# A change to a kernel

A Trainium2 kernel in raw Bass. Each change is traced through the code before it is run; then its result is given, and at the end why.

## The inputs

From the reference program:

~~~python
D_MODEL = 1024
BATCH = 1
SEQ = 256
DEPTH = 1
CHUNK = 64
PLE_DIM = 256
HEAD_DIM = 64
SWA_HEADS = 8
SWA_KV_HEADS = 2
SWA_GROUP = SWA_HEADS // SWA_KV_HEADS
WINDOW = 128
SWA_BLOCK = WINDOW
FOX_HEADS = 8
FOX_BLOCK = 128
D_FF = 4 * D_MODEL
N_BRANCH = 2
RMS_EPS = 1e-6
SWA_Q = SWA_HEADS * HEAD_DIM
SWA_KV = SWA_KV_HEADS * HEAD_DIM
FOX_W = FOX_HEADS * HEAD_DIM
GATE_W = N_BRANCH * D_MODEL
SPLIT_POINTS = tuple(np.cumsum([SWA_Q, SWA_KV, SWA_KV, FOX_W, FOX_W, FOX_W, FOX_HEADS]).tolist())
D_IN = SPLIT_POINTS[-1] + GATE_W
N_HEADS_A = 8
HEAD_DIM_A = 64
ROT_DIM = HEAD_DIM_A // 4
ROPE_THETA = 500000.0
N_HEADS_IDX = 8
HEAD_DIM_IDX = 64
TOPK_MAX = 256
Q_BLOCK = 128
N_HEADS_R = 4
HEAD_DIM_RK = 128
HEAD_DIM_RV = 256
RET_CHUNK = 128
RET_THETA = 10000.0
D_FF_2 = 2816
NORM_EPS = 1e-6
NEG = -1e30
D_IN_2 = sum(SPLIT_SIZES)
_drawn_inputs = setup_inputs
def setup_inputs(seed=0):
    out = dict(first_inputs(seed))
    for name, value in second_inputs(seed + 1).items():
        if name != "x":
            out[name + "_2"] = value
    return out
def setup_inputs(seed=0):
    import zlib
    import numpy as np
    out = dict(_drawn_inputs(seed))
    spreads = {}
    factors = {'g_mix': 6.805,
     'swa_sinks': 8.0,
     'g_mlp': 3.138,
     'g_ple': 132.809,
     'g_final': 2.716,
     'b_ada_2': 4.975,
     'norm1_w_2': 8.0,
     'gn_w_2': 8.0,
     'norm2_w_2': 8.0,
     'final_norm_w_2': 24.104}
    for name, (base, spread) in spreads.items():
        noise = np.random.default_rng([zlib.crc32(name.encode()), seed]).standard_normal(out[name].shape)
        drawn = base * np.exp(spread * noise) if base else spread * noise
        out[name] = __import__('jax').numpy.asarray(drawn.astype(out[name].dtype))
    for name, factor in factors.items():
        out[name] = (out[name] * factor).astype(out[name].dtype)
    return out
~~~

## The kernel

This version passes the check below. Parts that the changes do not touch are left out, as marked.

~~~python
from contextlib import ExitStack
import numpy as np
import concourse.bass as bass
from concourse import mybir
P = 128
F32 = mybir.dt.float32
F32R = mybir.dt.float32r
BF16 = mybir.dt.bfloat16
ALU = mybir.AluOpType
ACT = mybir.ActivationFunctionType
AX = mybir.AxisListType
SEQ = 256
TILES = SEQ // P
D = 1024
KT = D // P
HD = 64
# ... lines 17 to 22 stand in the diff
D_FF_2 = 2816
R_HEADS = 4
R_DK = 128
R_DV = 256
TOPK = 64
KEYS = P + SEQ
TILE_KEYS = [(0, P), (P, KEYS)]
RAW = 8
SPLIT = 4
AHEAD = 3
FFN_RAW = 6
FFN_AHEAD = 2
SQUARE = [(half, kp) for k0 in (0, 2) for half in (0, 1) for kp in (k0, k0 + 1)]
V_GMIX, V_GMLP, V_GPLE, V_NORM1, V_NORM2, V_GN, V_BADA, V_C = 0, 8, 16, 24, 32, 40, 48, 96
V_ROWS = 104
C_IDENT = 0
C_SWA = 128
C_CAUSAL = C_SWA + KEYS
C_UPPER = C_CAUSAL + KEYS
C_COS_A = C_UPPER + P
C_SIN_A = C_COS_A + 16
C_COS_R = C_SIN_A + 16
C_SIN_R = C_COS_R + P
C_COLS = C_SIN_R + P
def constants():
    q = np.arange(P)[:, None]
    c = np.zeros((P, C_COLS), np.float32)
    c[:, C_IDENT:C_IDENT + P] = np.eye(P)
    for t, (k0, k1) in enumerate(TILE_KEYS):
        k = np.arange(k1 - k0)[None, :]
        a = q + t * P
        chunk = a // 64 - k // 64
        c[:, C_SWA + k0:C_SWA + k1] = np.where((chunk >= 0) & (chunk <= 2), np.abs(a - k), FAR)
        c[:, C_CAUSAL + k0:C_CAUSAL + k1] = np.where(k <= a, 0.0, BIG)
# ... lines 57 to 90 left out
def build(nc, x, p, g_mix, w_in, b_forget, swa_sinks, w_br_swa, w_br_fox, w_mix_out, g_mlp, w_ff1, w_ff2,
# ... lines 92 to 165 left out
    for u in range(U_FN, U_FN + FFN_RAW):
        assert st.previous(u) <= u - FFN_RAW
    assert U_FFL % RAW == 0 and 12 % SPLIT == 0
    with ExitStack() as ctx:
        def sb(name, shape, dt=F32):
            return ctx.enter_context(nc.sbuf_tensor(name, shape, dt))
        sems = {}
        def sem(name):
            if name not in sems:
                sems[name] = ctx.enter_context(nc.semaphore(name))
            return sems[name]
        raw = sb("raw", [P, RAW, 2, 512])
        w_hi = sb("w_hi", [P, SPLIT, 2, 512], F32R)
        w_lo = sb("w_lo", [P, SPLIT, 2, 512], F32R)
        xT_hi = sb("xT_hi", [P, KT, SEQ], F32R)
        xT_lo = sb("xT_lo", [P, KT, SEQ], F32R)
        sT_hi = sb("sT_hi", [P, KT, SEQ], F32R)
        sT_lo = sb("sT_lo", [P, KT, SEQ], F32R)
        h = sb("h", [P, TILES, D])
        nat = sb("nat", [P, 2, TILES, 512])
        junk = sb("junk", [P, 512], BF16)
        cst = sb("cst", [P, C_COLS])
        zero_r = sb("zero_r", [P, P], F32R)
        identr = sb("identr", [P, P], F32R)
        slope_id = sb("slope_id", [P, HEADS, P], F32R)
        rstd_id = sb("rstd_id", [P, TILES, P])
# ... lines 192 to 203 stand in the diff
        ident = cst[:, C_IDENT:C_IDENT + P]
        causal = cst[:, C_CAUSAL:C_CAUSAL + KEYS]
        upper = cst[:, C_UPPER:C_UPPER + P]
# ... lines 207 to 213 stand in the diff
        sq = sm(28).rearrange("p (k i t) -> p k i t", i=2, t=2)
        nr8 = sm(2)
        neg_half = sm(8).rearrange("p (k t) -> p k t", t=2)
        half_rstd = sm(4).rearrange("p (k t) -> p k t", t=2)
        sink = sm(8)
        nsink = sm(8)
        bf = sm(8)
        rmin = sm(48).rearrange("p (n t) -> p n t", t=2)
        psum_e = sm(48).rearrange("p (n t) -> p n t", t=2)
        rden = sm(48).rearrange("p (n t) -> p n t", t=2)
# ... lines 224 to 230 stand in the diff
        ada_col = sm(32)
        iw = sm(16).rearrange("p (t n) -> p t n", t=2)
        top8 = sm(16).rearrange("p (t n) -> p t n", t=2)
        gate_a1 = sm(8)
        gate_a2 = sm(8)
        bns = sm(48).rearrange("p (r t s) -> p r t s", r=4, t=2)
        mv = sm(16).rearrange("p (r t s) -> p r t s", r=4, t=2)
        gvar = sm(8).rearrange("p (r t) -> p r t", r=4)
        grstd = sm(8).rearrange("p (r t) -> p r t", r=4)
        gshift = sm(8).rearrange("p (r t) -> p r t", r=4)
        def z(c0, *dims):
            n = int(np.prod(dims))
            assert c0 + n <= Z.shape[1]
            v = Z[:, c0:c0 + n]
            if len(dims) == 2:
                v = v.rearrange("p (a b) -> p a b", a=dims[0])
            if len(dims) == 3:
                v = v.rearrange("p (a b c) -> p a b c", a=dims[0], b=dims[1])
            return v
        prob = z(0, 2, KEYS)
        probT = z(768, 2, KEYS)
# ... lines 252 to 286 left out
        B = ctx.enter_context(nc.psum_tensor("B", [P, 8, 512], F32))
# ... lines 288 to 293 left out
        def _(sp):
# ... lines 295 to 300 left out
            sp.dma_start(cst[:, C_IDENT:C_IDENT + P], consts[:, C_IDENT:C_IDENT + P]).then_inc(sem("ident_in"), 16)
# ... lines 302 to 306 left out
            sp.dma_start(cst[:, P:], consts[:, P:]).then_inc(sem("consts_in"), 16)
# ... lines 308 to 390 left out
        def _(act):
            done = [0]
            def split_hi(u, n, landed_at, used_at):
# ... lines 394 to 396 left out
                nc.scalar.activation(w_hi[:, u % SPLIT, :, 0:n], raw[:, st.slot[u], :, 0:n], ACT.Copy).then_inc(hi_done, 1)
# ... lines 398 to 402 left out
            def wide_hi(banks, dst, kt0, scale=None, bias=None):
                for i, b in enumerate(banks):
                    act.wait_ge(sem("wt_done"), wt[0] + 1)
                    for kk in range(2):
                        kt = kt0 + 2 * i + kk
                        src = B[:, b, kk * SEQ:(kk + 1) * SEQ]
                        if scale is None:
                            if kk == 0:
                                last = nc.scalar.activation(dst[:, kt:kt + 2, :], B[:, b, :].rearrange("p (k n) -> p k n", k=2), ACT.Copy)
                        elif bias is None:
                            last = nc.scalar.activation(dst[:, kt, :], src, ACT.Copy, scale=vec[:, scale + kt:scale + kt + 1])
                        else:
                            last = nc.scalar.activation(dst[:, kt, :], src, ACT.Identity, scale=scale[:, kt:kt + 1], bias=bias[:, kt:kt + 1])
# ... lines 416 to 418 left out
            def squares(k, half, ready, count, src=None, tiles=range(TILES)):
                src = h if src is None else src
                for t in tiles:
# ... lines 422 to 425 left out
                    nc.scalar.activation(junk[:, :], src[:, t, 512 * half:512 * half + 512], ACT.Square, scale=D ** -0.5,
                                         accum_out=sq[:, k, half, t:t + 1]).then_inc(sem("squares"), 1)
                    squared_so_far[0] += 1
            def head_exp(n, swa):
# ... lines 430 to 432 left out
                for t, (k0, k1) in enumerate(TILE_KEYS):
                    last = nc.scalar.activation(prob[:, n % 2, k0:k1], B[:, 4 + n % 2, k0:k1], ACT.Exp, scale=-1.0,
# ... lines 435 to 437 left out
                last.then_inc(sem("exp_done"), 1)
            def head_pt(n):
# ... lines 440 to 442 left out
                nc.scalar.activation(probT[:, n % 2, :], B[:, 6, 0:KEYS], ACT.Copy).then_inc(sem("pt_copied"), 1)
            def head_out_hi(m, kt):
                act.wait_ge(sem("pv_done"), 2 * m + 2)
                nc.scalar.activation(sT_hi[:, kt, :], B[:, 7, (m % 2) * SEQ:(m % 2 + 1) * SEQ], ACT.Copy).then_inc(sem("aT_hi"), 1)
            def to_nat(k, t, src, scale, dst=None):
                return nc.scalar.activation(nat[:, k % 2, t, 0:512] if dst is None else dst, src, ACT.Copy, scale=scale)
            act.dma_start(vrows[0:8, :], g_mix[0].rearrange("(k p) -> k p", p=P)).then_inc(sem("g_mix_in"), 16)
            act.wait_ge(sem("vec_T"), 1)
            nc.scalar.activation(vec[:, 0:8], B[:, 7, 0:8], ACT.Copy).then_inc(sem("vec_done"), 1)
# ... lines 452 to 461 left out
            nc.scalar.activation(vec[:, 8:], B[:, 7, 8:V_ROWS], ACT.Copy).then_inc(sem("vec_done"), 1)
            act.wait_ge(units_used, 4)
            for t in range(TILES):
# ... lines 465 to 469 left out
                last = to_nat(0, t, B[:, t, 2 * P:2 * P + 8], r, fz[:, t, :])
            last.then_inc(sem("evac"), 1)
            for c in range(1, 5):
                split_to(4 * c + 3 + AHEAD)
                act.wait_ge(units_used, 4 * c + 4)
                if 2 <= c < 4:
                    act.wait_ge(sem("natT_bank"), 2 * c - 3)
                for t in range(TILES):
                    bank = B[:, 2 * (c % 2) + t, :]
                    r = rstd[:, 0, t:t + 1]
                    if c == 4:
                        last = to_nat(c, t, bank, r, vb[:, t, :])
                    else:
                        last = to_nat(c, t, bank, nr8[:, t:t + 1] if c < 3 else r)
                last.then_inc(sem("evac"), 1)
                if c == 1:
                    act.wait_ge(sem("f_logit"), 1)
                    nc.scalar.activation(fa, fz, ACT.Abs).then_inc(sem("f_act"), 1)
                    act.wait_ge(sem("f_act"), 1)
                    nc.scalar.activation(fa, fa, ACT.Exp, scale=-1.0).then_inc(sem("f_act"), 1)
                    act.wait_ge(sem("f_act"), 2)
# ... lines 491 to 498 stand in the diff
                if n < 16 and n % 4 == 3:
                    c = 5 + n // 4
                    act.wait_ge(units_used, u + 1)
                    for t in range(TILES):
                        g = n // 4
                        last = nc.scalar.activation(gates[:, t, g // 2, 512 * (g % 2):512 * (g % 2) + 512], B[:, 2 * (c % 2) + t, :],
                                                    ACT.Tanh, scale=half_rstd[:, 0, t:t + 1])
                    last.then_inc(sem("evac"), 1)
                if n < 16:
                    head_exp(n, n < HEADS)
                if 0 <= n - 2 < 16:
                    head_pt(n - 2)
                if 4 <= n < 20 and n % 2 == 0:
                    head_out_hi(n // 2 - 2, n // 2 - 2)
            split_to(U_MO + 1)
            wide_hi((2, 3), xT_hi, 0)
            split_to(U_MO + 1 + AHEAD)
            wide_hi((0, 1), xT_hi, 4)
            split_to(U_MO + 6 + AHEAD)
            wide_hi((2, 3), sT_hi, 0, V_GMLP)
            split_to(U_MO + 7 + AHEAD)
            nc.scalar.activation(ctmp, vec[:, V_C:V_C + 8], ACT.Tanh, scale=0.5).then_inc(sem("c_tanh"), 1)
# ... lines 521 to 525 left out
            def relu2(j_done):
                for t in range(TILES):
                    nc.scalar.activation(nat[:, 0, t, :], B[:, t, :], ACT.Relu, scale=rstd[:, 1, t:t + 1]).then_inc(sem("relu"), 1)
# ... lines 529 to 531 left out
            def hidden_hi(banks=(0, 1)):
                for i in banks:
                    b = 2 + i
                    nc.scalar.activation(xT_hi[:, 2 * i:2 * i + 2, :], B[:, b, :].rearrange("p (k n) -> p k n", k=2),
                                         ACT.Copy).then_inc(sem("hid_hi"), 1)
# ... lines 537 to 542 left out
            with act.Fori(1, FF_CHUNKS) as j:
                def loop_split(r):
# ... lines 545 to 547 left out
                    nc.scalar.activation(w_hi[:, u % SPLIT, :, :], raw[:, st.slot[u], :, :], ACT.Copy).then_inc(hi_done, 1)
# ... lines 549 to 563 left out
            nc.scalar.activation(xT_hi[:, 4:6, :], B[:, 0, :].rearrange("p (k n) -> p k n", k=2), ACT.Copy).then_inc(sem("pT_hi"), 1)
# ... lines 565 to 569 left out
            nc.scalar.activation(pp0, B[:, 0, :], ACT.Copy).then_inc(sem("pp0_done"), 1)
            act.wait_ge(sem("ada_used"), 4 * KT)
            def ada_upper(i):
                for c, v, n in ADA_PARTS[i]:
                    nc.scalar.activation(ada_hi[:, c:c + n], ada_acc[:, v:v + n], ACT.Copy).then_inc(sem("ada_hi"), 1)
            def ple_gate(half):
                if half == 0:
                    act.wait_ge(units_used, U_PG + 4)
                for t in range(TILES):
# ... lines 579 to 582 left out
                    nc.scalar.activation(pg[:, t, 512 * half:512 * half + 512], B[:, 4 + 2 * half + t, :], ACT.Tanh,
                                         scale=half_rstd[:, 1, t:t + 1]).then_inc(sem("pg_exp"), 1)
# ... lines 585 to 597 left out
            nc.scalar.activation(ada_rows, B[0:8, 0, :], ACT.Copy).then_inc(sem("ada_rows_out"), 1)
# ... lines 599 to 606 left out
            def gate_rows(i):
                act.wait_ge(sem("gate_sum"), i + 1)
                nc.scalar.activation(gate_b[:, i // 2, 512 * (i % 2):512 * (i % 2) + 512], B[:, 4 + i, :], ACT.Copy,
                                     scale=0.5).then_inc(sem("gate_b"), 1)
# ... lines 611 to 620 left out
            for q in range(60):
# ... lines 622 to 624 left out
                if q % 4 == 3:
# ... lines 626 to 628 left out
                    for t in range(TILES):
                        bank = B[:, 2 * (c % 2) + t, :]
                        if c == 1:
                            for dup in range(2):
                                to_nat(1, t, bank[:, 0:HD], 1.0, nat[:, 1, t, dup * HD:(dup + 1) * HD])
                            last = to_nat(1, t, bank[:, HD:HD + 8], HEADS ** -0.5, iw[:, t, :])
# ... lines 635 to 640 left out
                        elif c in (9, 10):
                            last = nc.scalar.activation(gr[:, t, 512 * (c - 9):512 * (c - 8)], bank, ACT.Tanh, scale=0.5)
                        else:
                            if c == 11 and t == 0:
                                act.wait_ge(sem("aT_lo"), 12)
                            last = nc.scalar.activation(gates2[(c - 11) // 2, (c - 11) % 2][:, t, :], bank, ACT.Tanh, scale=0.5)
# ... lines 647 to 659 left out
                if q >= 47 and (q - 47) % 3 == 0 and (q - 47) // 3 < R_HEADS:
# ... lines 661 to 664 left out
                    for t in range(TILES):
                        last = nc.scalar.activation(nat[:, i % 2, t, 0:R_DV], B[:, 6 + i % 2, t * R_DV:(t + 1) * R_DV], ACT.Identity,
                                                    scale=grstd[:, i, t:t + 1], bias=gshift[:, i, t:t + 1])
# ... lines 668 to 682 left out
            def ffn_hi(par, count):
                act.wait_ge(sem("ffn_T"), count)
                nc.scalar.activation(sT_hi[:, 2 * par:2 * par + 2, :], B[:, 2 + par, :].rearrange("p (k n) -> p k n", k=2),
                                     ACT.Copy).then_inc(sem("ffn_hi"), 1)
            def ffn_tanh(par):
                nc.scalar.activation(ffn_gate[:, par, :].rearrange("p (t n) -> p t n", t=2), B[:, 0:2, 0:256], ACT.Tanh,
                                     scale=0.5).then_inc(sem("ffn_tanh"), 1)
# ... lines 690 to 693 left out
            with act.Fori(0, (FN_CHUNKS - 1) // 2) as i:
                def ffn_split(q):
# ... lines 696 to 699 left out
                    nc.scalar.activation(w_hi[:, u % SPLIT, :, :], raw[:, st.slot[u], :, :], ACT.Copy).then_inc(hi_done, 1)
# ... lines 701 to 714 left out
        def _(dve):
            done = [0]
            chain = [0]
            def link(ins):
                chain[0] += 1
                ins.then_inc(sem("dve_chain"), 1)
                dve.wait_ge(sem("dve_chain"), chain[0])
            def split_to(u_last):
                for u in range(done[0], u_last + 1):
                    dve.wait_ge(hi_done, u + 1)
                    n = spans(u)
                    nc.vector.tensor_tensor(w_lo[:, u % SPLIT, :, 0:n], raw[:, st.slot[u], :, 0:n],
                                            w_hi[:, u % SPLIT, :, 0:n].bitcast(F32), ALU.subtract).then_inc(lo_done, 1)
                done[0] = max(done[0], u_last + 1)
            wt = [0]
            def wide_lo(banks, hi, lo, kt0, scale=None):
                for i, b in enumerate(banks):
                    dve.wait_ge(sem("wt_hi"), wt[0] + 1)
                    k = kt0 + 2 * i
                    if scale is None:
                        last = nc.vector.tensor_tensor(lo[:, k:k + 2, :], B[:, b, :].rearrange("p (k n) -> p k n", k=2),
                                                       hi[:, k:k + 2, :].bitcast(F32), ALU.subtract)
                    else:
                        for kt in (k, k + 1):
                            last = nc.vector.scalar_tensor_tensor(lo[:, kt, :], B[:, b, (kt - k) * SEQ:(kt - k + 1) * SEQ],
                                                                  vec[:, scale + kt:scale + kt + 1], hi[:, kt, :].bitcast(F32),
                                                                  ALU.mult, ALU.subtract)
# ... lines 742 to 753 left out
            def head_min(n, swa):
                dve.wait_ge(sem("scores_done"), n + 1)
                for t, (k0, k1) in enumerate(TILE_KEYS):
                    last = nc.vector.tensor_reduce(rmin[:, n, t:t + 1], B[:, 4 + n % 2, k0:k1], AX.X, ALU.min)
                if swa:
                    link(last)
                    last = nc.vector.tensor_scalar(rmin[:, n, :], rmin[:, n, :], nsink[:, n:n + 1], None, ALU.min)
                last.then_inc(sem("rmin_done"), 1)
            def head_norm(n, swa):
                dve.wait_ge(sem("exp_done"), n + 1)
                if swa:
                    link(nc.vector.tensor_tensor(psum_e[:, n, :], psum_e[:, n, :], esink[:, n, :], ALU.add))
                link(nc.vector.reciprocal(rden[:, n, :], psum_e[:, n, :]))
                for t, (k0, k1) in enumerate(TILE_KEYS):
                    last = nc.vector.tensor_scalar(prob[:, n % 2, k0:k1], prob[:, n % 2, k0:k1], rden[:, n, t:t + 1], None, ALU.mult)
                last.then_inc(sem("probs_done"), 1)
            def head_out_lo(m, kt):
                dve.wait_ge(sem("aT_hi"), m + 1)
                nc.vector.tensor_tensor(sT_lo[:, kt, :], B[:, 7, (m % 2) * SEQ:(m % 2 + 1) * SEQ],
                                        sT_hi[:, kt, :].bitcast(F32), ALU.subtract).then_inc(sem("aT_lo"), 1)
            nc.vector.memset(zero_r[:, :].bitcast(F32), 0.0)
# ... lines 775 to 780 stand in the diff
            split_to(0)
            wide_lo((2, 3), xT_hi, xT_lo, 4, V_GMIX)
            split_to(3)
            mean_square(0, 4).then_inc(sem("ms_done"), 1)
            dve.wait_ge(sem("rstd_done"), 1)
            nc.vector.tensor_scalar(half_rstd[:, 0, :], rstd[:, 0, :], 0.5, None, ALU.mult).then_inc(sem("half_done"), 1)
            nc.vector.tensor_scalar(nr8, rstd[:, 0, :], -HD ** -0.5, None, ALU.mult).then_inc(sem("nr8_done"), 1)
            split_to(AHEAD + 2)
            dve.wait_ge(sem("consts_in"), 16)
            nc.vector.tensor_copy(identr[:, :], ident)
            nc.vector.tensor_copy(swa_dist[:, :], cst[:, C_SWA:C_SWA + KEYS])
            nc.vector.tensor_copy(causal_r[:, :], causal)
# ... lines 793 to 799 stand in the diff
            dve.wait_ge(sem("nsink"), 1)
            dve.wait_ge(sem("forget_in"), 16)
            dve.wait_ge(sem("evac"), 1)
            for t in range(TILES):
                last = nc.vector.tensor_tensor(fz[:, t, :], fz[:, t, :], bf, ALU.add)
            last.then_inc(sem("f_logit"), 1)
# ... lines 806 to 819 stand in the diff
                    head_min(n, n < HEADS)
                if 0 <= n - 1 < 16:
                    head_norm(n - 1, n - 1 < HEADS)
                if n >= 4 and n % 2 == 0 and n < 20:
                    head_out_lo(n // 2 - 2, n // 2 - 2)
            def gate_branch(g, half, bank):
                for t in range(TILES):
                    v = gates[:, t, g, 512 * half:512 * half + 512]
                    nc.vector.scalar_tensor_tensor(v, v, 1.0, B[:, bank + t, :], ALU.add, ALU.mult).then_inc(sem("gated"), 1)
            def merge(half, count):
                for t in range(TILES):
                    dve.wait_ge(sem("gated"), count + t + 1)
                    nc.vector.tensor_tensor(nat[:, half, t, :], gates[:, t, 0, 512 * half:512 * half + 512],
                                            gates[:, t, 1, 512 * half:512 * half + 512], ALU.add).then_inc(sem("mixed_done"), 1)
            def add_h(t, half, bank, factor=1.0):
                v = h[:, t, 512 * half:512 * half + 512]
                nc.vector.scalar_tensor_tensor(v, B[:, bank, :], factor, v, ALU.mult, ALU.add).then_inc(sem("h_done"), 1)
            dve.wait_ge(sem("evac"), 9)
            dve.wait_ge(units_used, U_BR + 2)
            gate_branch(0, 0, 2)
            dve.wait_ge(units_used, U_BR + 4)
# ... lines 841 to 865 left out
            link(nc.vector.tensor_scalar(ctmp, ctmp, 0.5, 0.5, ALU.mult, ALU.add))
            link(nc.vector.tensor_tensor(silu_c, ctmp, vec[:, V_C:V_C + 8], ALU.mult))
# ... lines 868 to 872 left out
            for q in range(4):
                dve.wait_ge(sem(f"ada_in{q}"), 16)
                nc.vector.tensor_scalar(ada_acc[:, 1536 * q:1536 * (q + 1)], ada_raw[:, q, :], silu_c[:, 0:1], None,
                                        ALU.mult).then_inc(sem("ada_used"), 1)
            def hidden_lo(i, count):
                    b = 2 + i
                    dve.wait_ge(sem("hid_hi"), count)
                    nc.vector.tensor_tensor(xT_lo[:, 2 * i:2 * i + 2, :], B[:, b, :].rearrange("p (k n) -> p k n", k=2),
                                            xT_hi[:, 2 * i:2 * i + 2, :].bitcast(F32), ALU.subtract).then_inc(sem("hid_lo"), 1)
            hidden_lo(0, 1)
            hidden_lo(1, 2)
            with dve.Fori(1, FF_CHUNKS) as j:
# ... lines 885 to 887 left out
                for r in range(AHEAD, 8 + AHEAD):
                    u = U_FFL + r
                    dve.wait_ge(hi_done, j * 8 + (u - 7))
                    nc.vector.tensor_tensor(w_lo[:, u % SPLIT, :, :], raw[:, st.slot[u], :, :],
                                            w_hi[:, u % SPLIT, :, :].bitcast(F32), ALU.subtract).then_inc(lo_done, 1)
                    if r >= 7 + AHEAD - 1:
                        hidden_lo(r - 9, j * 2 + (r - 8))
                    if r % 2 == 0:
# ... lines 896 to 898 left out
                        nc.vector.scalar_tensor_tensor(ada_acc[:, 1536 * q:1536 * (q + 1)], ada_raw[:, q, :], silu_now,
                                                       ada_acc[:, 1536 * q:1536 * (q + 1)], ALU.mult, ALU.add).then_inc(sem("ada_used"), 1)
# ... lines 901 to 903 left out
            nc.vector.tensor_tensor(xT_lo[:, 4:6, :], B[:, 0, :].rearrange("p (k n) -> p k n", k=2), xT_hi[:, 4:6, :].bitcast(F32),
                                    ALU.subtract).then_inc(sem("pT_lo"), 1)
# ... lines 906 to 916 left out
            def ada_lower(i):
                for c, v, n in ADA_PARTS[i]:
                    ada_parts[0] += 1
                    dve.wait_ge(sem("ada_hi"), ada_parts[0])
                    nc.vector.tensor_tensor(ada_lo[:, c:c + n], ada_acc[:, v:v + n], ada_hi[:, c:c + n].bitcast(F32),
                                            ALU.subtract).then_inc(sem("ada_lo"), 1)
            def add_ple(half, tiles):
                for t in tiles:
                    v = pg[:, t, 512 * half:512 * half + 512]
                    dve.wait_ge(sem("pg_exp"), 2 * half + t + 1)
                    link(nc.vector.scalar_tensor_tensor(v, v, 1.0, B[:, 2 * t + half, :] if t or half else pp0, ALU.add, ALU.mult))
                    hv = h[:, t, 512 * half:512 * half + 512]
                    nc.vector.scalar_tensor_tensor(hv, v, 0.5, hv, ALU.mult, ALU.add).then_inc(sem("h_done"), 1)
                    dve.wait_ge(sem("h_done"), 9 + 2 * half + t)
                    nc.vector.tensor_tensor(v, hv, g_row[:, 512 * half:512 * half + 512], ALU.mult).then_inc(sem("hg_done"), 1)
# ... lines 932 to 936 left out
            nc.vector.tensor_scalar(half_rstd[:, 1, :], rstd[:, 2, :], 0.5, None, ALU.mult).then_inc(sem("half_done"), 1)
# ... lines 938 to 945 left out
            link(mean_square(3, 20))
            link(nc.vector.tensor_tensor(ms[:, 4, :], sq[:, 4, 0, :], sq[:, 4, 1, :], ALU.add))
            nc.vector.scalar_tensor_tensor(ms[:, 4, :], ms[:, 3, :], EPS, ms[:, 4, :], ALU.mult, ALU.add).then_inc(sem("ms_done"), 1)
            def scaled_identity(k, roots):
                dve.wait_ge(sem("rstd_done"), roots)
                for t in range(TILES):
                    nc.vector.tensor_scalar(rstd_id[:, t, :], ident, rstd[:, k, t:t + 1], None, ALU.mult).then_inc(sem("rstd_id"), 1)
            def wide_lo_affine(banks, hi, lo, kt0, a, b, count):
                for i, bk in enumerate(banks):
# ... lines 955 to 960 left out
                    for kk in range(2):
                        nc.vector.tensor_scalar(v[:, kk, :], B[:, bk, kk * SEQ:(kk + 1) * SEQ], a[:, k + kk:k + kk + 1],
                                                b[:, k + kk:k + kk + 1], ALU.mult, ALU.add).then_inc(sem("affine"), 1)
                    dve.wait_ge(sem("affine"), count + k + 2)
                    nc.vector.tensor_tensor(lo[:, k:k + 2, :], v, hi[:, k:k + 2, :].bitcast(F32), ALU.subtract).then_inc(sem("affine_lo"), 1)
# ... lines 966 to 968 left out
            for i, v in enumerate((0, 3)):
                link(nc.vector.tensor_tensor(ada_col[:, 16 * i:16 * i + 16], B[:, 0, 16 * i:16 * i + 16],
                                             vec[:, V_BADA + 8 * v:V_BADA + 8 * v + 16], ALU.add))
                nc.vector.scalar_tensor_tensor((gate_a1, gate_a2)[i], ada_col[:, 16 * i + 8:16 * i + 16], 1.0,
                                               vec[:, (V_NORM1, V_NORM2)[i]:(V_NORM1, V_NORM2)[i] + 8], ALU.add, ALU.mult)\
                    .then_inc(sem(f"mod_{i + 1}"), 1)
            nc.vector.tensor_scalar(vec[:, V_GN:V_GN + 8], vec[:, V_GN:V_GN + 8], 0.5, None, ALU.mult).then_inc(sem("gn_half"), 1)
# ... lines 976 to 981 left out
            for t in range(TILES):
                nc.vector.tensor_scalar(h[:, t, :], pg[:, t, :], rstd[:, 3, t:t + 1], None, ALU.mult).then_inc(sem("y_ready"), 1)
            def rotate(x1, x2, cos, sin, shape):
# ... lines 985 to 987 left out
                nc.vector.tensor_tensor(v[0], x1, cos, ALU.mult)
                nc.vector.tensor_tensor(v[1], x2, sin, ALU.mult)
                link(nc.vector.tensor_tensor(v[2], x1, sin, ALU.mult))
                nc.vector.tensor_tensor(x1, v[0], v[1], ALU.subtract)
                link(nc.vector.tensor_tensor(x2, x2, cos, ALU.mult))
                nc.vector.tensor_tensor(x2, v[2], x2, ALU.add).then_inc(sem("roped"), 1)
            def rope(k, heads):
                v = nat[:, k % 2, :, 0:heads * HD].rearrange("p t (h d) -> p t h d", d=HD)
                tab = [cst[:, c:c + 16].rearrange("p (t d) -> p t d", t=2)[:, :, None, :].to_broadcast([P, 2, heads, 8]) for c in (C_COS_A, C_SIN_A)]
                rotate(v[:, :, :, 0:8], v[:, :, :, 8:16], *tab, (2, heads, 8))
            def rope_full(k):
                v = nat[:, k % 2, :, :].rearrange("p t (h d) -> p t h d", d=R_DK)
                tab = [cst[:, c:c + P].rearrange("p (t d) -> p t d", t=2)[:, :, None, :].to_broadcast([P, 2, R_HEADS, 64]) for c in (C_COS_R, C_SIN_R)]
                rotate(v[:, :, :, 0:64], v[:, :, :, 64:128], *tab, (2, R_HEADS, 64))
            TOP_ROUNDS = (21, 22, 23, 25, 26, 27, 29, 30)
            ROPE = {4: (4, HEADS), 8: (5, 2), 12: (6, HEADS), 16: (7, HEADS)}
            COPY = {8: (4, iqT, (6, 7), 2), 12: (5, ikT, (6,), 1), 16: (6, qsT, (6, 7), 2), 20: (7, ksT, (6, 7), 2),
                    28: (8, qrT, (6, 7), 2), 32: (9, krT, (6, 7), 2)}
            for q in range(60):
# ... lines 1007 to 1017 left out
                if 13 <= q < 21:
                    i = q - 13
                    if i == 0:
                        link(nc.vector.tensor_scalar(score, causal, -1.0, 0.0, ALU.mult, ALU.add))
# ... lines 1022 to 1024 left out
                    for t, (k0, k1) in enumerate(TILE_KEYS):
                        last = nc.vector.scalar_tensor_tensor(score[:, k0:k1], prob[:, i % 2, k0:k1], iw[:, t, i:i + 1], score[:, k0:k1],
                                                              ALU.mult, ALU.add)
                    last.then_inc(sem("index_sum"), 1)
                if q in TOP_ROUNDS:
                    i = TOP_ROUNDS.index(q)
                    if i == 0:
                        dve.wait_ge(sem("index_sum"), HEADS)
                    src = work if i else score
                    for t, (k0, k1) in enumerate(TILE_KEYS):
                        last = nc.vector.max(top8[:, t, :], src[:, k0:k1])
                    link(last)
                    for t, (k0, k1) in enumerate(TILE_KEYS):
                        last = nc.vector.match_replace(work[:, k0:k1], top8[:, t, :], src[:, k0:k1], TAKEN)
                    link(last)
                if q == 31:
                    link(nc.vector.tensor_scalar(work, work, TAKEN / 2, BIG, ALU.is_gt, ALU.mult))
# ... lines 1042 to 1048 left out
                if q in (40, 44):
                    dve.wait_ge(sem("evac"), 9 + c)
                    for t in range(TILES):
                        v = gr[:, t, 512 * (c - 10):512 * (c - 9)]
                        nc.vector.scalar_tensor_tensor(v, v, 1.0, B[:, 2 * ((c - 1) % 2) + t, :], ALU.add, ALU.mult).then_inc(sem("gr_done"), 1)
                if q >= 44 and (q - 44) % 3 == 0 and (q - 44) // 3 < R_HEADS:
# ... lines 1055 to 1059 left out
                    nc.vector.tensor_tensor(prob[:, i % 2, :], B[:, 4 + i % 2, 0:KEYS], decay[:, i, :], ALU.mult).then_inc(sem("decayed"), 1)
                if q >= 46 and (q - 46) % 3 == 0 and (q - 46) // 3 < R_HEADS:
# ... lines 1062 to 1065 left out
                    link(last)
                    for t in range(TILES):
                        last = nc.vector.bn_aggr(mv[:, i, t, :], bns[:, i, t, :])
                    link(last)
                    nc.vector.tensor_scalar(gvar[:, i, :], mv[:, i, :, 1], EPS, None, ALU.add).then_inc(sem("gvar"), 1)
                if q >= 47 and (q - 47) % 3 == 0 and (q - 47) // 3 < R_HEADS:
                    i = (q - 47) // 3
                    dve.wait_ge(sem("grstd"), i + 1)
                    nc.vector.scalar_tensor_tensor(gshift[:, i, :], mv[:, i, :, 0], -1.0, grstd[:, i, :], ALU.mult, ALU.mult)\
                        .then_inc(sem("gshift"), 1)
                if q >= 48 and (q - 48) % 3 == 0 and (q - 48) // 3 < R_HEADS:
                    i = (q - 48) // 3
                    dve.wait_ge(sem("og_done"), i + 1)
                    for t in range(TILES):
                        v = gr[:, t, i * R_DV:(i + 1) * R_DV]
                        nc.vector.tensor_tensor(v, nat[:, i % 2, t, 0:R_DV], v, ALU.mult).then_inc(sem("y_gated"), 1)
            wide_lo((4, 5), xT_hi, xT_lo, 0, V_GN)
            wide_lo((6, 7), xT_hi, xT_lo, 4, V_GN)
            def gate_branch2(g, half, bank):
                for t in range(TILES):
                    v = gates2[g, half][:, t, :]
                    nc.vector.scalar_tensor_tensor(v, v, 1.0, B[:, bank + t, :], ALU.add, ALU.mult).then_inc(sem("gated"), 1)
# ... lines 1088 to 1092 left out
            def add_gated(t, half, bank, g, i):
# ... lines 1094 to 1096 left out
                link(nc.vector.tensor_tensor(v, B[:, bank, :], gate_b[:, g, 512 * half:512 * half + 512], ALU.mult))
# ... lines 1098 to 1132 left out
            def ffn_lo(par, count):
                dve.wait_ge(sem("ffn_hi"), count)
                nc.vector.tensor_tensor(sT_lo[:, 2 * par:2 * par + 2, :], B[:, 2 + par, :].rearrange("p (k n) -> p k n", k=2),
                                        sT_hi[:, 2 * par:2 * par + 2, :].bitcast(F32), ALU.subtract).then_inc(sem("ffn_lo"), 1)
            def ffn_hidden(par, count):
                dve.wait_ge(sem("ffn_tanh"), count)
                a = ffn_gate[:, par, :].rearrange("p (t n) -> p t n", t=2)
                nc.vector.scalar_tensor_tensor(a, a, 1.0, B[:, 0:2, 0:256], ALU.add, ALU.mult).then_inc(sem("ffn_silu"), 1)
                dve.wait_ge(sem("ffn_silu"), count)
                nc.vector.tensor_tensor(ffn_hid[:, par, :].rearrange("p (t n) -> p t n", t=2), B[:, 0:2, 256:512], a, ALU.mult)\
# ... lines 1143 to 1146 left out
            with dve.Fori(0, (FN_CHUNKS - 1) // 2) as i:
                def ffn_split(q):
                    u = U_FNL + q
                    dve.wait_ge(hi_done, i * 12 + (u + 1))
                    nc.vector.tensor_tensor(w_lo[:, u % SPLIT, :, :], raw[:, st.slot[u], :, :],
                                            w_hi[:, u % SPLIT, :, :].bitcast(F32), ALU.subtract).then_inc(lo_done, 1)
# ... lines 1153 to 1165 left out
            def final_norm(t):
                dve.wait_ge(sem("rstd_done"), 6 + t)
                for half in range(2):
                    hv = h[:, t, 512 * half:512 * half + 512]
                    nc.vector.scalar_tensor_tensor(hv, hv, rstd[:, 6, t:t + 1], grow2[:, 512 * half:512 * half + 512], ALU.mult,
                                                   ALU.mult).then_inc(sem("y_ready"), 1)
# ... lines 1172 to 1182 left out
        def _(pe):
# ... lines 1184 to 1187 left out
            def unit_pair(u, xh, xl, kt0, banks, first, last, n=None):
                n = spans(u) if n is None else n
                s = u % SPLIT
                for kk in range(2):
                    for t in range(TILES):
                        rows = slice(t * P, (t + 1) * P)
                        m = mm3(B[:, banks[t], 0:n], xh[:, kt0 + kk, rows], xl[:, kt0 + kk, rows],
                                w_hi[:, s, kk, 0:n], w_lo[:, s, kk, 0:n], first and kk == 0, last and kk == 1)
                m.then_inc(units_used, 1)
            def last_unit(u, xh, xl, kt0, banks):
                s = u % SPLIT
                for t in range(TILES):
                    rows = slice(t * P, (t + 1) * P)
                    for kk in range(2):
                        m = mm3(B[:, banks[t], :], xh[:, kt0 + kk, rows], xl[:, kt0 + kk, rows], w_hi[:, s, kk, :], w_lo[:, s, kk, :],
                                False, kk == 1)
                    m.then_inc(units_used if t else sem("last_first_tile"), 1)
            def unit_wide(u, xh, xl, kt, banks, first, last):
                s = u % SPLIT
                for t in range(TILES):
                    rows = slice(t * P, (t + 1) * P)
                    for half in range(2):
                        m = mm3(B[:, banks[t][half], :], xh[:, kt, rows], xl[:, kt, rows], w_hi[:, s, half, :], w_lo[:, s, half, :],
# ... lines 1211 to 1218 left out
            def head_slices(n):
                return 64 * (n % 2), 64 * (n % 2) + 64, (n % HEADS) // 2
            def head_pt(n):
# ... lines 1222 to 1224 left out
                for i, (k0, q0) in enumerate(((0, 0), (P, P), (2 * P, 2 * P))):
                    m = nc.tensor.transpose(B[:, 6, i * P:(i + 1) * P], prob[:, n % 2, k0:k0 + P], ident)
# ... lines 1227 to 1244 left out
            for c in range(5):
                banks = (2 * (c % 2), 2 * (c % 2) + 1)
                for kp in range(4):
                    u = 4 * c + kp
                    if c == 0:
                        pe.wait_ge(sem("wt_lo"), max(kp + 1, 2))
                    elif c == 1 and kp == 0:
                        pe.wait_ge(sem("wt_lo"), 4)
                    if c >= 2 and kp == 0:
                        pe.wait_ge(sem("evac"), c - 1)
                    pe.wait_ge(lo_done, u + 1)
                    unit_pair(u, xT_hi, xT_lo, 2 * kp, banks, kp == 0, kp == 3)
                if c == 0:
                    pe.wait_ge(sem("vectors_in"), 112)
                    pe.wait_ge(sem("vec_done"), 1)
                    nc.tensor.transpose(B[:, 7, 0:V_ROWS], vrows[0:V_ROWS, :], ident[0:V_ROWS, 0:V_ROWS]).then_inc(sem("vec_T"), 1)
                if c >= 1:
                    k = c - 1
                    pe.wait_ge(sem("evac"), c)
                    if k:
                        pe.wait_ge(sem("natT_copied"), k)
                    if k == 0:
                        transposes((4,), lambda t, kk: nat[:, 0, t, kk * P:(kk + 1) * P], "natT_bank")
# ... lines 1268 to 1279 stand in the diff
                kp = u % 4
                if n < 16:
                    if kp == 0:
                        pe.wait_ge(sem("evac"), c - 1)
                    pe.wait_ge(lo_done, u + 1)
                    unit_pair(u, xT_hi, xT_lo, 2 * kp, (2 * (c % 2), 2 * (c % 2) + 1), kp == 0, kp == 3)
                else:
                    i = n - 16
                    if i == 0:
                        pe.wait_ge(sem("aT_lo"), 4)
                        pe.wait_ge(sem("evac"), 8)
                    if i == 2:
                        pe.wait_ge(sem("evac"), 9)
                    pe.wait_ge(lo_done, u + 1)
                    unit_pair(u, sT_hi, sT_lo, 2 * (i % 2), ((2, 3), (0, 1))[i // 2], i % 2 == 0, i % 2 == 1)
                if n < 16:
                    if n == 0:
                        pe.wait_ge(sem("tables"), 1)
                        pe.wait_ge(sem("natT_copied"), 4)
                        pe.wait_ge(sem("cum_lo"), 1)
                    if n >= 2:
                        pe.wait_ge(sem("exp_done"), n - 1)
                    p0, p1, kq = head_slices(n)
                    if n < HEADS:
                        qT, kT, kk = qaT, kaT, n // 4
                    else:
                        qT, kT, kk = qbT, kbT, kq
                    for t, (k0, k1) in enumerate(TILE_KEYS):
                        s = B[:, 4 + n % 2, k0:k1]
                        rows = slice(t * P, (t + 1) * P)
                        nc.tensor.matmul(s, qT[p0:p1, kq, rows], kT[p0:p1, kk, 0:k1 - k0], start=True, stop=False)
                        if n < HEADS:
# ... lines 1312 to 1322 stand in the diff
                    head_pt(n - 2)
                if 0 <= n - 3 < 16:
                    k = n - 3
                    if k < HEADS:
                        head_pv(k, va, HD * (k // 4))
                    else:
                        head_pv(k, vb, HD * (k - HEADS))
            pe.wait_ge(sem("aT_lo"), 8)
            for i in range(4):
                u = U_BR + 4 + i
                pe.wait_ge(lo_done, u + 1)
                unit_pair(u, sT_hi, sT_lo, 4 + 2 * (i % 2), ((4, 5), (6, 7))[i // 2], i % 2 == 0, i % 2 == 1)
                if i == 2:
                    pe.wait_ge(sem("mixed_done"), 2)
                    transposes((2, 3), lambda t, k: nat[:, 0, t, k * P:(k + 1) * P], "wt_done")
            def half_rows(src, half):
                return lambda t, k: src[:, t, half * 512 + k * P:half * 512 + (k + 1) * P]
            for i, (half, kp) in enumerate(SQUARE):
                if half == 0:
                    pe.wait_ge(sem("wt_lo"), 4 + kp + 1)
                elif kp == 0:
# ... lines 1344 to 1396 left out
            for i in range(8):
# ... lines 1398 to 1405 left out
                if i in (2, 5):
# ... lines 1407 to 1410 left out
                    for k in range(4):
                        row = 4 * j + k
                        onehot = one_row[:, 7 - row:15 - row]
                        nc.tensor.matmul(B[0:8, 0, :], onehot, ada_hi[:, k * 512:(k + 1) * 512], start=row == 0, stop=False)
                        m = nc.tensor.matmul(B[0:8, 0, :], onehot, ada_lo[:, k * 512:(k + 1) * 512], start=False, stop=row == 7)
# ... lines 1416 to 1441 left out
            for q in range(60):
# ... lines 1443 to 1459 left out
                if 13 <= q < 21:
# ... lines 1461 to 1466 left out
                    for t, (k0, k1) in enumerate(TILE_KEYS):
                        m = nc.tensor.matmul(B[:, 4 + i % 2, k0:k1], iqT[p0:p0 + 64, i // 2, t * P:(t + 1) * P],
                                             ikT[p0:p0 + 64, 0, 0:k1 - k0], start=True, stop=True)
                    m.then_inc(sem("index_done"), 1)
                if 33 <= q < 41:
                    n = q - 17
                    if n == 16:
                        pe.wait_ge(sem("selected"), 1)
                        pe.wait_ge(sem("index_relu"), HEADS)
                        pe.wait_ge(sem("natT_copied"), 8)
                    else:
                        pe.wait_ge(sem("exp_done"), n - 1)
                    p0, p1, kq = head_slices(n)
                    for t, (k0, k1) in enumerate(TILE_KEYS):
                        s = B[:, 4 + n % 2, k0:k1]
                        nc.tensor.matmul(s, qsT[p0:p1, kq, t * P:(t + 1) * P], ksT[p0:p1, kq, 0:k1 - k0], start=True, stop=False)
                        m = nc.tensor.matmul(s, identr[:, :], selected[:, k0:k1], start=False, stop=True)
# ... lines 1484 to 1492 left out
                    pe.wait_ge(sem("exp_done"), 24)
# ... lines 1494 to 1575 left out
            for t in range(TILES):
                rows = slice(t * P, (t + 1) * P)
                for half in range(2):
                    for e in range(2):
                        k = (U_FNE + e) % SPLIT
                        m = mm3(B[:, acc[t][half], :], sT_hi[:, e, rows], sT_lo[:, e, rows], w_hi[:, k, half, :], w_lo[:, k, half, :],
# ... lines 1582 to 1602 left out
~~~

## The check

Each version is built for the chip and then run in the instruction-level simulator with its race detector on. The run must end, and the outputs must be finite and agree with the reference within bounds. A version can fail by a data race, a semaphore race, a deadlock, NaN or inf, wrong values, a read of memory that it has not written, or a refusal by the build. The simulator fills memory that was never written with NaN and refuses most reads of bytes that still belong to an earlier tile. The race detector takes semaphore waits and drains, with what follows from them, as order. Queue order serves between TensorE's matmuls and transposes, except in the row-tile case below; on another engine it does not order a compute instruction's write after an earlier compute instruction's read, whatever the distance. It also counts as data races, when nothing orders them, two engines on one PSUM bank and 32-partition quadrant, reads included; two matmuls from different row tiles of one tiling mode into one bank and quadrant; and two Pool instructions in which different Q7 cores both read or both write the same 16 partitions, the cores being counted from each operand's start partition. A wait on an engine's compute instruction covers its earlier compute instructions. Most reads of SBUF or PSUM bytes last written under another tensor's name are refused, padding included.

## Change 1, to the kernel above

~~~diff
--- before.py
+++ after.py
@@ -17,6 +17,7 @@
 HEADS = 8
 EPS = 1e-6
 BIG = 1e30
+LO_ROW = 32
 TAKEN = -3e38
 FAR = float(2.0 ** 100)
 D_FF = 4096
@@ -192,12 +193,12 @@
         swa_dist = sb("swa_dist", [P, KEYS], F32R)
         causal_r = sb("causal_r", [P, KEYS], F32R)
         one_row = sb("one_row", [P, 16], F32R)
-        pick = sb("pick", [HEADS, HEADS, P], F32R)
-        cum = sb("cum", [HEADS, 4, SEQ], F32R)
+        pick = sb("pick", [LO_ROW + HEADS, HEADS, P], F32R)
+        cum = sb("cum", [LO_ROW + HEADS, 2, SEQ], F32R)
         ones_r = sb("ones_r", [P, P], F32R)
         vrows = sb("vrows", [P, P])
         vec = sb("vec", [P, V_ROWS])
-        small = sb("small", [P, 640])
+        small = sb("small", [P, 704])
         gate_b = sb("gate_b", [P, 2, D])
         Z = sb("Z", [P, 15360])
         ones = ones_r[:, :].bitcast(F32)
@@ -207,7 +208,7 @@
         at = [0]
         def sm(n):
             at[0] += n
-            assert at[0] <= 640
+            assert at[0] <= 704
             return small[:, at[0] - n:at[0]]
         rstd = sm(14).rearrange("p (k t) -> p k t", t=2)
         ms = sm(14).rearrange("p (k t) -> p k t", t=2)
@@ -224,7 +225,7 @@
         esink = sm(16).rearrange("p (n t) -> p n t", t=2)
         fz = sm(16).rearrange("p (t n) -> p t n", t=2)
         fa = sm(16).rearrange("p (t n) -> p t n", t=2)
-        lf = sm(16).rearrange("p (t n) -> p t n", t=2)
+        lf = sm(2 * (LO_ROW + HEADS)).rearrange("p (t n) -> p t n", t=2)
         silu_c = sm(8)
         silu_now = sm(1)
         ctmp = sm(8)
@@ -491,8 +492,8 @@
                     nc.scalar.activation(fa, fa, ACT.Ln, bias=1.0).then_inc(sem("f_act"), 1)
                 if c == 3:
                     act.wait_ge(sem("cum_done"), 1)
-                    nc.scalar.activation(cum[:, 0, :], B[0:HEADS, 7, 0:SEQ], ACT.Copy)
-                    nc.scalar.activation(cum[:, 2, :], B[0:HEADS, 7, 0:SEQ], ACT.Copy, scale=-1.0).then_inc(sem("cum_hi"), 1)
+                    nc.scalar.activation(cum[:, 0, :], B[0:LO_ROW + HEADS, 7, 0:SEQ], ACT.Copy)
+                    nc.scalar.activation(cum[:, 1, :], B[0:LO_ROW + HEADS, 7, 0:SEQ], ACT.Copy, scale=-1.0).then_inc(sem("cum_hi"), 1)
             for n in range(2 * HEADS + 4):
                 u = 20 + n
                 split_to(u + AHEAD)
@@ -775,6 +776,7 @@
             nc.vector.memset(one_row[:, :].bitcast(F32), 0.0).then_inc(sem("zeros"), 1)
             dve.wait_ge(sem("zeros"), 1)
             nc.vector.memset(one_row[:, 7:8].bitcast(F32), 1.0)
+            nc.vector.memset(lf, 0.0).then_inc(sem("lf_zero"), 1)
             nc.vector.memset(ones, 1.0).then_inc(sem("ones"), 1)
             dve.wait_ge(sem("vec_done"), 1)
             wide_lo((0, 1), xT_hi, xT_lo, 0, V_GMIX)
@@ -793,7 +795,9 @@
             split_to(AHEAD + 3)
             for i in range(HEADS):
                 nc.vector.tensor_scalar(slope_id[:, i, :], ident, 2.0 ** -(i + 1), None, ALU.mult)
-                last = nc.vector.tensor_copy(pick[:, i, :], cst[0:HEADS, C_IDENT + i:C_IDENT + i + 1].to_broadcast([HEADS, P]))
+                nc.vector.tensor_copy(pick[0:LO_ROW, i, :], cst[0:LO_ROW, C_IDENT + i:C_IDENT + i + 1].to_broadcast([LO_ROW, P]))
+                low = C_IDENT + LO_ROW + i
+                last = nc.vector.tensor_copy(pick[LO_ROW:LO_ROW + HEADS, i, :], cst[LO_ROW:LO_ROW + HEADS, low:low + 1].to_broadcast([HEADS, P]))
             last.then_inc(sem("tables"), 1)
             dve.wait_ge(sem("sinks_in"), 16)
             nc.vector.tensor_scalar(nsink, sink, -1.0, None, ALU.mult).then_inc(sem("nsink"), 1)
@@ -806,14 +810,17 @@
             split_to(7 + AHEAD)
             copy_T(0, kaT, (4,), 2)
             dve.wait_ge(sem("f_act"), 3)
-            nc.vector.scalar_tensor_tensor(lf, fz, 0.0, fa, ALU.min, ALU.subtract).then_inc(sem("log_f"), 1)
+            dve.wait_ge(sem("lf_zero"), 1)
+            for row in (0, LO_ROW):
+                nc.vector.scalar_tensor_tensor(lf[:, :, row:row + HEADS], fz, 0.0, fa, ALU.min, ALU.subtract).then_inc(sem("log_f"), 1)
             for k, dst in ((1, qaT), (2, qbT), (3, kbT)):
                 split_to(4 * k + 7 + AHEAD)
                 copy_T(k, dst, (4, 5), 2)
                 if k == 2:
                     dve.wait_ge(sem("cum_hi"), 1)
-                    link(nc.vector.tensor_tensor(cum[:, 1, :], B[0:HEADS, 7, 0:SEQ], cum[:, 0, :].bitcast(F32), ALU.subtract))
-                    nc.vector.tensor_scalar(cum[:, 3, :], cum[:, 1, :].bitcast(F32), -1.0, None, ALU.mult).then_inc(sem("cum_lo"), 1)
+                    low = slice(LO_ROW, LO_ROW + HEADS)
+                    link(nc.vector.tensor_tensor(cum[low, 0, :], B[low, 7, 0:SEQ], cum[low, 0, :].bitcast(F32), ALU.subtract))
+                    nc.vector.tensor_scalar(cum[low, 1, :], cum[low, 0, :].bitcast(F32), -1.0, None, ALU.mult).then_inc(sem("cum_lo"), 1)
             for n in range(2 * HEADS + 4):
                 split_to(20 + n + AHEAD)
                 if n < 16:
@@ -1268,12 +1275,12 @@
                     else:
                         transposes((4, 5), lambda t, kk: nat[:, k % 2, t, kk * P:(kk + 1) * P], "natT_bank")
                 if c == 2:
-                    pe.wait_ge(sem("log_f"), 1)
+                    pe.wait_ge(sem("log_f"), 2)
                     pe.wait_ge(sem("consts_in"), 16)
                     pe.wait_ge(sem("ones"), 1)
-                    nc.tensor.matmul(B[0:HEADS, 7, 0:P], lf[:, 0, :], upper, start=True, stop=True)
-                    nc.tensor.matmul(B[0:HEADS, 7, P:SEQ], lf[:, 0, :], ones, start=True, stop=False)
-                    nc.tensor.matmul(B[0:HEADS, 7, P:SEQ], lf[:, 1, :], upper, start=False, stop=True).then_inc(sem("cum_done"), 1)
+                    nc.tensor.matmul(B[0:LO_ROW + HEADS, 7, 0:P], lf[:, 0, :], upper, start=True, stop=True)
+                    nc.tensor.matmul(B[0:LO_ROW + HEADS, 7, P:SEQ], lf[:, 0, :], ones, start=True, stop=False)
+                    nc.tensor.matmul(B[0:LO_ROW + HEADS, 7, P:SEQ], lf[:, 1, :], upper, start=False, stop=True).then_inc(sem("cum_done"), 1)
             for n in range(2 * HEADS + 4):
                 u = 20 + n
                 c = u // 4
@@ -1312,11 +1319,10 @@
                             m = nc.tensor.matmul(s, slope_id[:, n, :], swa_dist[:, k0:k1], start=False, stop=True)
                         else:
                             hh = n - HEADS
-                            for lohi in range(2):
-                                nc.tensor.matmul(s, pick[:, hh, :], cum[:, lohi, 0:k1 - k0], start=False, stop=False)
-                                for kb in range(k0, k1, P):
-                                    nc.tensor.matmul(B[:, 4 + n % 2, kb:kb + P], cum[:, 2 + lohi, rows], pick[:, hh, :],
-                                                     start=False, stop=False)
+                            nc.tensor.matmul(s, pick[:, hh, :], cum[:, 0, 0:k1 - k0], start=False, stop=False)
+                            for kb in range(k0, k1, P):
+                                nc.tensor.matmul(B[:, 4 + n % 2, kb:kb + P], cum[:, 1, rows], pick[:, hh, :],
+                                                 start=False, stop=False)
                             m = nc.tensor.matmul(s, identr[:, :], causal_r[:, k0:k1], start=False, stop=True)
                     m.then_inc(sem("scores_done"), 1)
                 if 0 <= n - 2 < 16:
~~~

### Trace

1. The hunks, in order.
- `LO_ROW = 32` is added.
- `pick` becomes [40, 8, 128] and `cum` becomes [40, 2, 256], both F32R. `small` grows from 640 to 704 columns, and its assert follows.
- `lf` grows from `sm(16)` to `sm(80)`, viewed as [128, 2, 40].
- ScalarE: two Copies read `B[0:40, 7, 0:256]` into `cum[:, 0]` and, negated, `cum[:, 1]`; `cum_hi`.
- VectorE: a new `memset(lf, 0.0)` with the new semaphore `lf_zero`.
- VectorE: `pick` is filled by two copies per head, partitions 0:32 and 32:40; `tables`.
- VectorE: `lf` is written twice (columns 0:8 and 32:40), `log_f` twice; the lower parts go in place to `cum[32:40, 0]` and `cum[32:40, 1]`; `cum_lo`.
- TensorE: waits `log_f` 2; three matmuls write `B[0:40, 7]`.
- TensorE: the `lohi` loop goes; the forget-bias matmuls contract over 40 partitions in banks 4 and 5.

2. Space. Does `small` hold the longer `lf`? The old total was at most 640 by the old assert. `lf` adds 80 − 16 = 64, so the total is at most 704. `small` costs 256 bytes more per partition, `pick` keeps its free size of 8 × 128, and `cum` drops from 4096 to 2048 bytes. SBUF use shrinks.

3. `lf`: writers and readers. The memset covers all 80 columns and raises `lf_zero` to 1. `dve.wait_ge(sem("lf_zero"), 1)` stands before the two `scalar_tensor_tensor` writes, so the write after write is ordered. The two writes touch columns 0:8 and 32:40 of each tile, which are disjoint, and both only read `fz` and `fa`, behind `f_act` 3. `log_f` goes 1, then 2, both from VectorE, and `pe.wait_ge(sem("log_f"), 2)` needs both increments. Columns 8:32 hold zeros when TensorE reads `lf[:, t, :]`. The memset's neighbours write `one_row[:, 7:8]` and `ones`, other bytes. The `ones` increment still sits on the last memset. Nothing is left open here.

4. The cumulative-sum matmuls. `lf[:, 0, :]` is K = 128, M = 40; the output `B[0:40, 7, 0:128]` starts at partition 0 and spans quadrants 0 and 1. The first matmul has start and stop. The second has `start=True` on columns 128:256: it clears the bits of bank 7, not the data, so columns 0:128 survive. The third adds on 128:256, where the second set the bits. Result: rows 0:8 hold the cumulative sum, rows 8:32 hold zero, rows 32:40 hold a second copy of the sum.
Does the new quadrant 1 of bank 7 meet another engine? The earlier user is the transpose into `B[:, 7, 0:V_ROWS]` and ScalarE's `vec[:, 8:]` copy, over all 128 partitions in one instruction. That copy stands on the ScalarE queue before the `evac` increments, and TensorE at c = 2 passes `pe.wait_ge(sem("evac"), c)` before the cum matmuls. A wait on a later ScalarE instruction covers the copy.

5. ScalarE and VectorE on `cum`. ScalarE waits `cum_done` 1, reads 40 written PSUM rows, and writes rows 0:40 of both slots; `cum_hi` on the second covers the first. VectorE waits `cum_hi` 1, so its read of `B[32:40, 7]` follows ScalarE's reads of that bank. The `tensor_tensor` has one PSUM input and one SBUF input, all starting at partition 32, and overwrites `cum[32:40, 0]` in place with sum minus rounded sum. `link` orders the next instruction's read of `cum[low, 0]`. That instruction overwrites `cum[32:40, 1]`, last written by ScalarE behind `cum_hi`. After it: slot 0 holds hi in rows 0:8, zero in 8:32, lo in 32:40; slot 1 holds the negatives. TensorE waits `cum_lo` 1 at n = 0, before any `head_pv`, so later TensorE writes follow this bank 7 read. The ordering holds.

6. `pick`, rows 0:32. The source is `cst[0:32, i:i+1]`, column i of `np.eye(P)`, broadcast over 128. For i = 0 the one is in row 0, for i = 7 in row 7; rows 8:32 are zero. The reads follow `dve.wait_ge(sem("consts_in"), 16)` and the copy of `ident` into `identr`; the line that orders `ident_in` for VectorE is left out. The two copies per head write disjoint partitions, and `tables` on the last copy covers all sixteen.

7. `pick`, rows 32:40. Is the one in the row of the lower part of head i? `low = C_IDENT + LO_ROW + i` is 32 + i. The source `cst[32:40, 32+i]` is column 32 + i of the identity on rows 32 to 39, which is one at row 32 + i. For i = 0: row 32; i = 3: row 35; i = 7: column 39, row 39. `lf[:, :, 32:40]` holds head j in column 32 + j, so PSUM row 32 + i belongs to head i. The indices agree. Source and destination both start at partition 32, and all 40 × 8 × 128 elements of `pick` are written under its name.

8. The score matmuls, n = 8 to 15. Take n = 8, hh = 0, bank 4. For t = 0: (k0, k1) = (0, 128). `matmul(s, pick[:, 0, :], cum[:, 0, 0:128])` gives out[q, k] = cum[0, 0, k] + cum[32, 0, k] = hi + lo. The old loop gave the same sum in two matmuls. For kb = 0, `cum[:, 1, rows]` as stationary against `pick[:, 0, :]` gives out[q, c] = −hi[q] − lo[q], formerly slots 2 and 3. For t = 1: (128, 384), moving `cum[:, 0, 0:256]`, kb = 128 and 256, rows 128:256. For n = 15: hh = 7, bank 5, rows 7 and 39. Zero rows multiply finite zeros. The values match the old ones. The removed loop carried no waits or increments; `scores_done` stays on the causal matmul.

9. Row tiles. Does K = 40 collide with the QK matmul in the same bank? The check counts two matmuls from different row tiles of one tiling mode into one bank and quadrant as a race, and the Trainium skill's PSUM page states that different row tiles cannot access one PSUM bank at once and that software must synchronise them. The QK matmul reads `qT[p0:p1]` with `p0 = 64 * (n % 2)`, K = 64. For n = 8, p0 = 0 and `pick` starts at 0: one row tile. For n = 9, p0 = 64: the QK matmul runs on rows 64:128 into `B[:, 5, 0:128]`, all four quadrants. The next instruction contracts partitions 0:40 into the same bank with M = 128. The Trainium skill's TensorE page describes row groups as 32-row strips, and the advanced-details page names tilings of 64×64 and 32×32. K = 40 needs two strips, so it falls in the 64-row size, at position 0. The old K = 8 fit one 32-row strip, a different mode from K = 64. Now both matmuls are 64-row, at positions 64 and 0. No wait stands between `nc.tensor.matmul(s, qT[p0:p1, kq, rows], ...)` and the `pick` matmul, and queue order does not serve across row tiles. The pair repeats for both tiles at n = 9, 11, 13 and 15, and at t = 1 the QK matmul follows t = 0's K = 40 matmuls with only a K = 128 matmul between.

10. Weighing. Space, written bytes, semaphore counts and arithmetic close in steps 2 to 8. The one open fault is step 9: at n = 9, t = 0, a 64-row matmul at rows 64:128 and a 40-partition matmul at rows 0:64 write bank 5 with nothing but queue order between them, on every schedule. The rounding of K = 40 to the 64-row tile is inferred from the strip sizes; the Trainium skill does not say it outright. The forecast is a data race reported on bank 5 at the first odd forget head.

Verdict before the run: it fails with a data race (chance of passing: 15 in 100).

### Result

The version failed with a data race.

~~~text
PsumBankConflict: PSUM bank conflict (core 0): PE WRITE(B) and the earlier PE WRITE(B) both use PSUM bank 5, partitions 0-31, and nothing orders them: the earlier instruction is PE instruction #484 and engine PE is only synchronized with PE instructions through #443. PSUM collision: two Tensor Engine matmuls from different row tiles (stationary operands at SBUF partitions 64 and 0, tiling mode 64x128) write the same PSUM bank quadrant (partitions 0-127 and 0-127) without ordering. The PE array runs different row tiles of one tiling mode concurrently; on trn2 this is NRT error 1004 (PSUM_COLLISION) at 4 or more fp32 columns per matmul and silently wrong sums at 1-2 columns.
Prior Instruction I-3767 :  PE Matmult wait:S[exp_done]>=8 out=[dt.float32@B_set+2560:[[4096, 128], [1, 128]]] in=[dt.float32@Z_set+987392:[[15360, 64], [1, 128]], dt.float32@Z_set+986368:[[15360, 64], [1, 128]]] start_tensor_calc=True stop_tensor_calc=False tile_size=(64, 128) tile_position=(64, 0) 
Current Instruction I-3768 :  PE Matmult out=[dt.float32@B_set+2560:[[4096, 128], [1, 128]]] in=[dt.float32r@cum_set:[[512, 40], [1, 128]], dt.float32r@pick_set+128:[[1024, 40], [1, 128]]] start_tensor_calc=False stop_tensor_calc=False tile_size=(64, 128) tile_position=(0, 0) 
~~~

## Trying a fix

Step 9 found this fault. The bank 5 message is n = 9, t = 0: #3767 is the QK matmul at (64, 0), and #3768 is the `pick` matmul, whose K = 40 (`LO_ROW + HEADS`) gives tile (64, 128) at (0, 0). Contracting over more than 64 rows takes it out of the 64-row mode.

~~~diff
--- before.py
+++ after.py
@@ -18,5 +18,5 @@
 EPS = 1e-6
 BIG = 1e30
-LO_ROW = 32
+LO_ROW = 64
 TAKEN = -3e38
 FAR = float(2.0 ** 100)
@@ -199,5 +199,5 @@
         vrows = sb("vrows", [P, P])
         vec = sb("vec", [P, V_ROWS])
-        small = sb("small", [P, 704])
+        small = sb("small", [P, 768])
         gate_b = sb("gate_b", [P, 2, D])
         Z = sb("Z", [P, 15360])
@@ -209,5 +209,5 @@
         def sm(n):
             at[0] += n
-            assert at[0] <= 704
+            assert at[0] <= 768
             return small[:, at[0] - n:at[0]]
         rstd = sm(14).rearrange("p (k t) -> p k t", t=2)
~~~

With `LO_ROW = 64` both forget matmuls contract over 72 rows, which should round to the full 128-row mode, so only QK remains in the 64-row mode, at one position per bank. The `lf` columns become 144, within 768, and `cum` still saves more bytes than `small` adds. All 72 rows of `pick` and `cum` are written, and identity column 64 + i has its one in row 64 + i. The remaining risk is a hidden second fault. Chance of passing: 90 in 100.

The patched version passed the check.

The pass confirms that the patched lines clear the reported collision and that values agree; nothing ran on a chip. The patch cures the fault: the forget matmuls leave the 64-row mode, and no wait is added. One matmul over both halves per operand stays. It gives up 64 more columns of `small` and pads with zero rows 8:64. Another way is to order the two row tiles by waits at the odd heads: between the QK and `pick` matmuls of each `t`, and again before the QK matmul of `t = 1`, which follows the `t = 0` forget matmuls into the same bank.

## Why change 1 failed

The rule: two matmuls from different row tiles of one tiling mode, into one bank and quadrant, are not ordered by the queue. It comes from the check; the Trainium skill, PSUM — Partial Sum Buffer, reports error 1004 from four fp32 columns up. These write 128 or 256, so a chip would be harmed too (not run). Before the change `pick` had 8 partitions, likely a 32-row tile and so another mode.

The trace in hindsight. Step 9 decided it, and it holds. The doubt left open in step 10, whether K = 40 rounds to the 64-row tile, is settled by the printed tile size. Step 9's statement that K = 8 ran in a different mode stays an inference; the earlier pass agrees with it, but no tile size is printed. Step 6 rested on the left-out wait for `ident_in`, and step 5 on the left-out body of `head_pv`. The first run stopped at the race. The patched version ran to the end with the same layout at row 64, which supports step 8's arithmetic.

To carry over. When a change alters a matmul's contraction size, work out its row-tile size and position, and compare them with those of the unsynchronised matmuls into the same PSUM bank and quadrant. Within one tiling mode, matmuls at different row positions into the same PSUM bank and quadrant need an order other than the queue.
